# A change to a kernel

A Trainium2 kernel in Tile for eight cores. Each change is traced through the code before it is run; then its result is given, and at the end why.

## The inputs

From the reference program:

~~~python
D_MODEL = 1024
BATCH = 1
SEQ = 2048
DEPTH = 2
HEAD_DIM = 64
ATTN_W = D_MODEL // 2
N_Q_HEADS = ATTN_W // HEAD_DIM
N_KV_HEADS = N_Q_HEADS // 4
GQA_GROUP = N_Q_HEADS // N_KV_HEADS
KV_W = N_KV_HEADS * HEAD_DIM
CONV_W = D_MODEL // 4
CONV_HEADS = CONV_W // HEAD_DIM
CONV_K = 3
FFT_W = D_MODEL // 4
FFT_GROUP_DIM = 64
FFT_GROUPS = FFT_W // FFT_GROUP_DIM
MIX_W = ATTN_W + CONV_W + FFT_W
IN_SIZES = (ATTN_W, KV_W, KV_W, ATTN_W, CONV_W, CONV_W, CONV_W, CONV_W, FFT_W, FFT_W)
IN_W = sum(IN_SIZES)
GRID_W = 64
ROPE_THETA = 10000.0
ROPE_HALF = HEAD_DIM // 2
Q_BLOCK = 128
RMS_EPS = 1e-6
LN_EPS = 1e-5
DEEPNORM_ALPHA = (2 * DEPTH) ** 0.25
DEEPNORM_BETA = (8 * DEPTH) ** -0.25
ADA_SCALE = 0.1
kernel_name = "hybrid_parallel_heads_deepnorm_encoder"
_drawn_inputs = setup_float32
def setup_float32(seed: int = 0) -> dict:
    key = jax.random.key(0)
    ks = jax.random.split(key, 12)
    f32 = jnp.float32
    x = jax.random.normal(ks[0], (BATCH, SEQ, D_MODEL), f32)
    c = jax.random.normal(ks[1], (BATCH, D_MODEL), f32)
    w_ada = jax.random.normal(ks[2], (DEPTH, D_MODEL, 3 * D_MODEL), f32) * (D_MODEL ** -0.5) * ADA_SCALE
    b_ada = jax.random.normal(ks[3], (DEPTH, 3 * D_MODEL), f32) * 0.01
    w_in = jax.random.normal(ks[4], (DEPTH, D_MODEL, IN_W), f32) * (D_MODEL ** -0.5)
    q_gain = 1.0 + 0.05 * jax.random.normal(ks[5], (DEPTH, HEAD_DIM), f32)
    k_gain = 1.0 + 0.05 * jax.random.normal(ks[6], (DEPTH, HEAD_DIM), f32)
    conv_w = jax.random.normal(ks[7], (DEPTH, CONV_K, CONV_W), f32) * (CONV_K ** -0.5)
    f_mix = jax.random.normal(ks[8], (DEPTH, FFT_GROUPS, FFT_GROUP_DIM, FFT_GROUP_DIM), f32) * (FFT_GROUP_DIM ** -0.5)
    w_out = jax.random.normal(ks[9], (DEPTH, MIX_W, D_MODEL), f32) * (MIX_W ** -0.5) * DEEPNORM_BETA
    ln_g = 1.0 + 0.05 * jax.random.normal(ks[10], (DEPTH, D_MODEL), f32)
    ln_b = 0.01 * jax.random.normal(ks[11], (DEPTH, D_MODEL), f32)
    return {"x": x, "c": c, "w_ada": w_ada, "b_ada": b_ada, "w_in": w_in,
            "q_gain": q_gain, "k_gain": k_gain, "conv_w": conv_w, "f_mix": f_mix,
            "w_out": w_out, "ln_g": ln_g, "ln_b": ln_b}
def setup_float32(seed=0):
    import zlib
    import numpy as np
    out = dict(_drawn_inputs(seed))
    spreads = {}
    factors = {'b_ada': 8.0, 'q_gain': 8.0, 'k_gain': 8.0, 'ln_b': 3.952}
    for name, (base, spread) in spreads.items():
        noise = np.random.default_rng([zlib.crc32(name.encode()), seed]).standard_normal(out[name].shape)
        drawn = base * np.exp(spread * noise) if base else spread * noise
        out[name] = __import__('jax').numpy.asarray(drawn.astype(out[name].dtype))
    for name, factor in factors.items():
        out[name] = (out[name] * factor).astype(out[name].dtype)
    return out
def setup_inputs():
    return {k: jnp.asarray(v).astype(jnp.bfloat16) for k, v in setup_float32(0).items()}
~~~

## The kernel

This version passes the check below. Lines that stand in the diff are not repeated here, as marked.

~~~python
import numpy as np
import ml_dtypes
import concourse.bass as bass
from concourse import mybir
BF = mybir.dt.bfloat16
F16 = mybir.dt.float16
F32 = mybir.dt.float32
ALU = mybir.AluOpType
ACTF = mybir.ActivationFunctionType
AX = mybir.AxisListType
G8 = [list(range(8))]
SEQ, D = 2048, 1024
ALPHA = float(4 ** 0.25)
def input_shard_spec():
    eight = ("core_a", "core_b", "hbm")
    return {"x": (None, eight, None), "w_ada": (None, None, eight)}
def _tables():
    inv = 1.0 / (10000.0 ** (np.arange(0, 32, 2, dtype=np.float64) / 32))
    s = np.arange(SEQ)
    ra = (s // 64)[:, None] * inv
    ca = (s % 64)[:, None] * inv
    cos = np.concatenate([np.cos(ra), np.cos(ra), np.cos(ca), np.cos(ca)], 1)
    sin = np.concatenate([-np.sin(ra), np.sin(ra), -np.sin(ca), np.sin(ca)], 1)
    rope = np.stack([cos, sin], 1).reshape(8, 2, 128, 2, 64).transpose(0, 2, 1, 3, 4)
    rope = np.ascontiguousarray(rope.reshape(8, 128, 256)).astype(np.float32)
    n = np.arange(SEQ)
    dft = np.empty((8, 128, 16, 512), np.float32)
    for r in range(8):
        k = np.arange(256) + 256 * r
        ang = 2 * np.pi * ((n[:, None] * k[None, :]) % SEQ) / SEQ
        m = np.concatenate([np.cos(ang), np.sin(ang)], 1) / np.sqrt(SEQ)
        dft[r] = m.reshape(16, 128, 512).transpose(1, 0, 2)
    dft = dft.reshape(8, 128, 16 * 512).astype(ml_dtypes.bfloat16)
    c = np.arange(64)
    ang = 2 * np.pi * ((c[:, None] * c[None, :]) % 64) / 64
    chan = np.zeros((2, 128, 128), np.float32)
    for i in range(2):
        sl = slice(64 * i, 64 * i + 64)
        chan[0, sl, sl] = np.cos(ang) / 8 * 0.5
        chan[1, sl, sl] = -np.sin(ang) / 8 * 0.5
    chan = np.ascontiguousarray(chan.transpose(1, 0, 2)).reshape(128, 256).astype(ml_dtypes.bfloat16)
    mask = np.zeros((8, 128, 2, 8), np.float32)
    for r in range(8):
        if r > 0:
            mask[r, :, 0, r - 1] = 1
        if r < 7:
            mask[r, :, 1, r + 1] = 1
    mask = mask.reshape(8, 128, 16)
    ident = np.eye(128, dtype=np.float32)
    return rope, dft, chan, mask, ident
def kernel(tc, ins, outs):
    nc = tc.nc
    out = outs[0]
    rope_np, dft_np, chan_np, mask_np, ident_np = _tables()
    rope_d = nc.inline_tensor(rope_np, name="c_rope")
    dft_d = nc.inline_tensor(dft_np, name="c_dft")
    chan_d = nc.inline_tensor(chan_np, name="c_chan")
    mask_d = nc.inline_tensor(mask_np, name="c_mask")
    idb_d = nc.inline_tensor(ident_np.astype(ml_dtypes.bfloat16), name="c_idb")
    idh_d = nc.inline_tensor(ident_np.astype(np.float16), name="c_idh")
    pid = nc.sync.partition_id()
# ... lines 62 to 73 stand in the diff
        idb = cst.tile([128, 128], BF, name="idb")
        idh = cst.tile([128, 128], F16, name="idh")
        bc = cst.tile([60, 128], BF, name="bc")
# ... lines 77 to 83 stand in the diff
        chan = cst.tile([128, 2, 128], BF, name="chan")
# ... lines 85 to 149 stand in the diff
            nc.gpsimd.tensor_tensor(out=dst, in0=v[:, 0:n], in1=mhalf[:, 0:n], op=ALU.pow)
        def ln_norm(dst, src):
            st = wk.tile([128, 2, 6], F32, tag="st", name="st", bufs=4)
            mv = wk.tile([128, 2], F32, tag="mv", name="mv", bufs=4)
            rs = wk.tile([128, 1], F32, tag="rs", name="rs", bufs=4)
            for i in range(2):
                nc.vector.bn_stats(out=st[:, i, :], in_=src[:, i * 512:(i + 1) * 512])
            nc.vector.bn_aggr(out=mv[:], in_=st[:])
            rstd_of(rs[:], mv[:, 1:2], 1.0, 1e-5, 1)
            nc.vector.tensor_scalar(out=dst, in0=src, scalar1=mv[:, 0:1], scalar2=rs[:, 0:1], op0=ALU.subtract, op1=ALU.mult)
        for l in range(2):
            def wcols(j, a, b):
# ... lines 162 to 199 stand in the diff
                rs = wk.tile([128, 8], F32, tag="rsq", name="rsq")[:, 0:nh]
                xn_ = wk.tile([128, 8, 64], F16, tag="xnq", name="xnq")[:, 0:nh, :]
                t1 = wk.tile([128, 8, 64], F16, tag="t1", name="t1")[:, 0:nh, :]
                t2 = wk.tile([128, 8, 64], F16, tag="t2", name="t2")[:, 0:nh, :]
                nc.scalar.activation(sq, src, ACTF.Square)
                nc.vector.tensor_reduce(out=ss, in_=sq, axis=AX.X, op=ALU.add)
                rstd_of(rs, ss, 1.0 / 64, 1e-6, nh)
                nc.vector.tensor_tensor(out=xn_, in0=src, in1=rs.unsqueeze(2).to_broadcast([128, nh, 64]), op=ALU.mult)
                ct = tab[:, rt, i, 0, :].unsqueeze(1).to_broadcast([128, nh, 64])
                nc.vector.tensor_tensor(out=t1, in0=xn_, in1=ct, op=ALU.mult)
# ... lines 210 to 221 stand in the diff
            VU = cst.tile([128, 8, 776], BF, name="VU")
            em = cst.tile([128, 2, 2], BF, name="em")
# ... lines 224 to 254 stand in the diff
                i3 = cc.remote_dma_broadcast_einops(EA[:].rearrange("p r a b -> p r (a b)"), em[:].rearrange("p a b -> p (a b)"), remote_sem=cc.sems[2], repeat="R p f -> S p R f")
                cc.wait_inc(cc.sems[0], i1, acquire=[KA[:]])
                cc.wait_inc(cc.sems[1], i2, acquire=[VU[:]])
                cc.wait_inc(cc.sems[2], i3, acquire=[EA[:]])
            VA = VU[:, :, 0:264].rearrange("p r (t g f) -> p r t g f", t=2, g=2)
            UA = VU[:, :, 264:776].rearrange("p r (t f) -> p r t f", t=2)
            KAf = KA[:].rearrange("p r f -> p (r f)")
# ... lines 262 to 423 stand in the diff
                    cc.wait_inc(cc.sems[0], i1, acquire=[ya_[:]])
                nc.sync.dma_start(out=out[0].rearrange("(r t p) f -> t p r f", p=128, t=2)[rt][:, :, n * 512:(n + 1) * 512], in_=ya_[:])
~~~

## The check

Each version is built for the chip and then run in the instruction-level simulator with its race detector on. The run must end, and the outputs must be finite and agree with the reference within bounds. A version can fail by a data race, a semaphore race, a deadlock, NaN or inf, wrong values, a read of memory that it has not written, or a refusal by the build. The simulator fills memory that was never written with NaN and refuses most reads of bytes that still belong to an earlier tile. Tile gives a tile its slot at its first write; tiles of one tag take their slots in the order in which the code first writes them, while other ready work may be reordered; a deadlock over slots is found when the kernel is built.

## Change 1, to the kernel above

~~~diff
--- before.py
+++ after.py
@@ -62,12 +62,15 @@
     with (
         tc.sbuf_pool(name="cst", bufs=1) as cst,
         tc.sbuf_pool(name="wk", bufs=2) as wk,
-        tc.psum_pool(name="pm", bufs=3) as pm_,
+        tc.psum_pool(name="pm", bufs=2) as pm_,
+        tc.psum_pool(name="psm", bufs=1) as sm_,
         tc.psum_pool(name="ps", bufs=2) as ps_,
         tc.psum_pool(name="po", bufs=1) as po_,
     ):
-        def mm(dtype=F32, shape=(128, 512)):
+        def mm(dtype=F32, shape=(128, 2, 512)):
             return pm_.tile(list(shape), dtype, tag="mm", name="mm")
+        def sm(dtype=F32, shape=(128, 512)):
+            return sm_.tile(list(shape), dtype, tag="sm", name="sm")
         xs = [cst.tile([128, D], BF, name=f"x0_{rt}") for rt in range(2)]
         cT = cst.tile([128, 8], BF, name="cT")
         wada = [cst.tile([128, 8, 384], BF, name=f"wada{l}", tag="wada") for l in range(2)]
@@ -77,7 +80,7 @@
         rope = cst.tile([128, 2, 2, 64], F32, name="rope")
         mask = cst.tile([128, 2, 8], F32, name="mask")
         gains = cst.tile([128, 2, 2, 64], BF, name="gains")
-        COLS = [(512, 768), (2304, 2560), (1280, 2048), (0, 512), (768, 1280), (2048, 2304), (2560, 2816)]
+        COLS = [(512, 768), (2304, 2560), (1280, 1536), (1792, 2048), (0, 512), (768, 1280), (2048, 2304), (2560, 2816), (1536, 1792)]
         win = [[cst.tile([128, 8, b - a], BF, name=f"win{l}_{i}", tag=f"win{i}") for i, (a, b) in enumerate(COLS)] for l in range(2)]
         wout = [cst.tile([128, 8, D], BF, name=f"wout{l}", tag="wout") for l in range(2)]
         dft = cst.tile([128, 16, 512], BF, name="dft")
@@ -85,65 +88,79 @@
         fm = cst.tile([128, 2, 2, 128], BF, name="fm")
         lng = [cst.tile([128, D], BF, name=f"lng{l}", tag="lng") for l in range(2)]
         lnb = [cst.tile([128, D], BF, name=f"lnb{l}", tag="lnb") for l in range(2)]
-        ld = nc.sync.dma_start
+        lds = []
+        SYNC = mybir.DependencyInfo(mybir.DependencyClass.Sync, mybir.DependencyReason.DATA)
+        def ld(out, in_, **kw):
+            d = nc.sync.dma_start(out=out, in_=in_, **kw)
+            if len(lds) >= 3:
+                tc.add_manual_dep(d.ins, lds[-3].ins.name, SYNC, reason="keep the DMA queues short")
+            lds.append(d)
+            return d
+        lda = nc.scalar.dma_start
+        lda(out=cT[:], in_=ins["c"].rearrange("o (j p) -> p (o j)", p=128), allow_slow_non_contiguous=True)
+        lda(out=idb[:], in_=idb_d[:, :])
+        lda(out=bc[0:48, :], in_=ins["b_ada"].rearrange("l (t p) -> (l t) p", p=128))
+        lda(out=bc[48:60, :], in_=ins["conv_w"].rearrange("l j (t p) -> (l j t) p", p=128))
+        lda(out=idh[:], in_=idh_d[:, :])
+        ld(out=wada[0][:], in_=ins["w_ada"][0].rearrange("(j p) n -> p j n", p=128))
         for rt in range(2):
             ld(out=xs[rt][:], in_=ins["x"][0, rt * 128:(rt + 1) * 128, :])
-        ld(out=cT[:], in_=ins["c"].rearrange("o (j p) -> p (o j)", p=128), allow_slow_non_contiguous=True)
-        ld(out=wada[0][:], in_=ins["w_ada"][0].rearrange("(j p) n -> p j n", p=128))
-        ld(out=idb[:], in_=idb_d[:, :])
-        ld(out=bc[0:48, :], in_=ins["b_ada"].rearrange("l (t p) -> (l t) p", p=128))
-        ld(out=bc[48:60, :], in_=ins["conv_w"].rearrange("l j (t p) -> (l j t) p", p=128))
         wv = [ins["w_in"][l].rearrange("(j p) n -> p j n", p=128) for l in range(2)]
         def load_w(l, idx):
             for i in idx:
                 a, b = COLS[i]
                 ld(out=win[l][i][:], in_=wv[l][:, :, a:b])
+        ld(out=rope[:].rearrange("p a b c -> p (a b c)"), in_=rope_d[bass.ds(pid, 1), :, :].rearrange("o p f -> p (o f)"))
         load_w(0, [0, 1])
-        ld(out=rope[:].rearrange("p a b c -> p (a b c)"), in_=rope_d[bass.ds(pid, 1), :, :].rearrange("o p f -> p (o f)"))
-        ld(out=idh[:], in_=idh_d[:, :])
         for l in range(2):
             for i, nm in enumerate(("q_gain", "k_gain")):
-                nc.gpsimd.dma_start(out=gains[:, l, i, :], in_=ins[nm][l:l + 1, :].partition_broadcast(128).rearrange("p o f -> p (o f)"))
-        load_w(0, [2, 3])
+                lda(out=gains[:, l, i, :], in_=ins[nm][l:l + 1, :].partition_broadcast(128).rearrange("p o f -> p (o f)"))
+        load_w(0, [2, 3, 4])
         ld(out=mask[:].rearrange("p a b -> p (a b)"), in_=mask_d[bass.ds(pid, 1), :, :].rearrange("o p f -> p (o f)"))
-        load_w(0, [4, 5, 6])
-        ld(out=wada[1][:], in_=ins["w_ada"][1].rearrange("(j p) n -> p j n", p=128))
+        load_w(0, [5, 6, 7, 8])
         ld(out=chan[:].rearrange("p a b -> p (a b)"), in_=chan_d[:, :])
         nc.gpsimd.memset(fm[:], 0.0)
         for l in range(2):
             for g in range(4):
                 po = 64 * (g % 2)
                 ld(out=fm[po:po + 64, l, g // 2, po:po + 64], in_=ins["f_mix"][l, g])
-        ld(out=dft[:].rearrange("p a b -> p (a b)"), in_=dft_d[bass.ds(pid, 1), :, :].rearrange("o p f -> p (o f)"))
-        for l in range(2):
-            ld(out=wout[l][:], in_=ins["w_out"][l].rearrange("(j p) n -> p j n", p=128))
+        dftv = dft_d[bass.ds(pid, 1), :, :].rearrange("o p f -> p (o f)").rearrange("p (a b) -> p a b", b=512)
+        for i in range(4):
+            ld(out=dft[:, 4 * i:4 * i + 4, :], in_=dftv[:, 4 * i:4 * i + 4, :])
+        ld(out=wada[1][:], in_=ins["w_ada"][1].rearrange("(j p) n -> p j n", p=128))
+        def load_out(l):
+            for i in range(2):
+                ld(out=wout[l][:, 4 * i:4 * i + 4, :], in_=ins["w_out"][l, 512 * i:512 * i + 512, :].rearrange("(j p) n -> p j n", p=128))
             ld(out=lng[l][:], in_=ins["ln_g"][l:l + 1, :].partition_broadcast(128).rearrange("p o f -> p (o f)"))
             ld(out=lnb[l][:], in_=ins["ln_b"][l:l + 1, :].partition_broadcast(128).rearrange("p o f -> p (o f)"))
-        load_w(1, range(7))
+        load_out(0)
+        load_w(1, range(9))
+        load_out(1)
         mhalf = cst.tile([128, 16], F32, name="mhalf")
-        nc.gpsimd.memset(mhalf[:], -0.5)
+        nc.vector.memset(mhalf[:], -0.5)
         ones = cst.tile([128, 128], BF, name="ones")
         nc.vector.memset(ones[:], 1.0)
         modm = cst.tile([128, 2, 3], F32, name="modm")
-        moda = cst.tile([128, 8, 2, 3], F32, name="moda")
-        mod = cst.tile([128, 2, 24], F32, name="mod")
+        moda = [cst.tile([128, 8, 3], F32, name=f"moda{l}") for l in range(2)]
+        mod = [cst.tile([128, 24], F32, name=f"mod{l}") for l in range(2)]
         bct = cst.tile([128, 60], F32, name="bct")
-        pbt = mm(BF, (128, 60))
-        nc.tensor.transpose(pbt[:, :], bc[:, :], idb[0:60, 0:60])
-        nc.vector.tensor_copy(bct[:], pbt[:])
-        for l in range(2):
-            pmod = mm(F32, (128, 3))
+        def modulation(l):
+            pmod = sm(F32, (128, 3))
             for t in range(3):
                 for j in range(8):
                     nc.tensor.matmul(pmod[:, t:t + 1], wada[l][:, j, t * 128:(t + 1) * 128], cT[:, j:j + 1],
                                      start=(j == 0), stop=(j == 7))
-            nc.vector.tensor_copy(modm[:, l, :], pmod[:])
-            with tc.collective(replica_groups=G8, shared_outs=[moda[:]], sems=1) as cc:
-                i1 = cc.remote_dma_broadcast_einops(moda[:, :, l, :], modm[:, l, :], remote_sem=cc.sems[0], repeat="R p f -> S p R f")
-                cc.wait_inc(cc.sems[0], i1, acquire=[moda[:]])
-            nc.vector.tensor_tensor(out=mod[:, l, :].rearrange("p (r t) -> p r t", t=3), in0=moda[:, :, l, :],
+            nc.scalar.copy(modm[:, l, :], pmod[:])
+            with tc.collective(replica_groups=G8, shared_outs=[moda[l][:]], sems=1) as cc:
+                i1 = cc.remote_dma_broadcast_einops(moda[l][:], modm[:, l, :], remote_sem=cc.sems[0], repeat="R p f -> S p R f")
+                cc.wait_inc(cc.sems[0], i1, acquire=[moda[l][:]])
+            nc.vector.tensor_tensor(out=mod[l][:].rearrange("p (r t) -> p r t", t=3), in0=moda[l][:],
                                     in1=bct[:, l * 24:(l + 1) * 24].rearrange("p (r t) -> p r t", t=3), op=ALU.add)
-            nc.vector.tensor_scalar(out=mod[:, l, 8:16], in0=mod[:, l, 8:16], scalar1=1.0, scalar2=None, op0=ALU.add)
+            nc.vector.tensor_scalar(out=mod[l][:, 8:16], in0=mod[l][:, 8:16], scalar1=1.0, scalar2=None, op0=ALU.add)
+        modulation(0)
+        pbt = sm(BF, (128, 60))
+        nc.tensor.transpose(pbt[:, :], bc[:, :], idb[0:60, 0:60])
+        nc.scalar.copy(bct[:], pbt[:])
         def rstd_of(dst, src, scale, eps, n):
             v = wk.tile([128, 16], F32, tag="ve", name="ve", bufs=4)
             nc.vector.tensor_scalar(out=v[:, 0:n], in0=src, scalar1=scale, scalar2=eps, op0=ALU.mult, op1=ALU.add)
@@ -162,38 +179,24 @@
                 for i, (c, d) in enumerate(COLS):
                     if c <= a and b <= d:
                         return win[l][i][:, j, a - c:b - c]
-            hT = cst.tile([128, 8, 256], BF, name="hT")
-            for rt in range(2):
-                xn = wk.tile([128, D], BF, tag="xn", name="xn")
-                ln_norm(xn[:], xs[rt][:])
-                pt = mm(BF, (128, 8, 128))
-                for j in range(8):
-                    nc.tensor.transpose(pt[:, j, :], xn[:, j * 128:(j + 1) * 128], idb[:])
-                for j in range(8):
-                    o = hT[:, j, rt * 128:(rt + 1) * 128]
-                    if j % 2 == 0:
-                        nc.scalar.activation(o, pt[:, j, :], ACTF.Identity, bias=mod[:, l, j:j + 1], scale=mod[:, l, 8 + j:9 + j])
-                    else:
-                        nc.vector.tensor_scalar(out=o, in0=pt[:, j, :], scalar1=mod[:, l, 8 + j:9 + j], scalar2=mod[:, l, j:j + 1],
-                                                op0=ALU.mult, op1=ALU.add)
-            def proj_rows(ps, rt, a, b):
-                for j in range(8):
-                    nc.tensor.matmul(ps, hT[:, j, rt * 128:(rt + 1) * 128], wcols(j, a, b), start=(j == 0), stop=(j == 7))
-            def proj_cols(ps, a):
-                for j in range(8):
-                    nc.tensor.matmul(ps, wcols(j, a, a + 128), hT[:, j, :], start=(j == 0), stop=(j == 7))
-            tab = cst.tile([128, 2, 2, 2, 64], F16, name="tab")
+            tab = cst.tile([128, 2, 2, 2, 64], F16, name="tab", tag="tab", bufs=2)
             for rt in range(2):
                 for i in range(2):
                     sc = 0.125 if i == 0 else 1.0
                     nc.vector.scalar_tensor_tensor(out=tab[:, rt, i, 0, :], in0=rope[:, rt, 0, :], scalar=sc, in1=gains[:, l, i, :],
                                                    op0=ALU.mult, op1=ALU.mult)
-                    gsw = gains[:, l, i, :].rearrange("p (h s f) -> p h s f", h=2, s=2)
+                    gsw = gains[:, l, i, :].rearrange("p (h s f) -> p h s f", h=2, s=2)[:, :, ::-1, :]
                     tv = tab[:, rt, i, 1, :].rearrange("p (h s f) -> p h s f", h=2, s=2)
                     rv = rope[:, rt, 1, :].rearrange("p (h s f) -> p h s f", h=2, s=2)
-                    for s in range(2):
-                        nc.vector.scalar_tensor_tensor(out=tv[:, :, s, :], in0=rv[:, :, s, :], scalar=sc, in1=gsw[:, :, 1 - s, :],
-                                                       op0=ALU.mult, op1=ALU.mult)
+                    for h in range(2):
+                        nc.vector.scalar_tensor_tensor(out=tv[:, h], in0=rv[:, h], scalar=sc, in1=gsw[:, h], op0=ALU.mult, op1=ALU.mult)
+            hT = cst.tile([128, 8, 256], F16, name="hT")
+            def proj_rows(ps, rt, a, b):
+                for j in range(8):
+                    nc.tensor.matmul(ps, hT[:, j, rt * 128:(rt + 1) * 128], wcols(j, a, b), start=(j == 0), stop=(j == 7))
+            def proj_cols(ps, a):
+                for j in range(8):
+                    nc.tensor.matmul(ps, wcols(j, a, a + 128), hT[:, j, :], start=(j == 0), stop=(j == 7))
             def norm_rope(dst, src, rt, i, nh):
                 sq = wk.tile([128, 8, 64], F32, tag="sq", name="sq")[:, 0:nh, :]
                 ss = wk.tile([128, 8], F32, tag="ss", name="ss")[:, 0:nh]
@@ -210,12 +213,10 @@
                 xv = xn_.rearrange("p n (h s f) -> p n h s f", h=2, s=2)
                 t2v = t2.rearrange("p n (h s f) -> p n h s f", h=2, s=2)
                 sv = tab[:, rt, i, 1, :].rearrange("p (h s f) -> p h s f", h=2, s=2)
-                for s in range(2):
-                    for h in range(2):
-                        nc.vector.tensor_tensor(out=t2v[:, :, h, s, :], in0=xv[:, :, h, 1 - s, :],
-                                                in1=sv[:, h, s, :].unsqueeze(1).to_broadcast([128, nh, 16]), op=ALU.mult)
+                for h in range(2):
+                    nc.vector.tensor_tensor(out=t2v[:, :, h], in0=xv[:, :, h, ::-1, :],
+                                            in1=sv[:, h].unsqueeze(1).to_broadcast([128, nh, 2, 16]), op=ALU.mult)
                 nc.vector.tensor_tensor(out=dst, in0=t1, in1=t2, op=ALU.add)
-            kr = wk.tile([128, 2, 2, 64], F16, tag="kr", name="kr", bufs=1)
             km = cst.tile([128, 256], F16, name="km")
             KA = cst.tile([128, 8, 256], F16, name="KA")
             vu = cst.tile([128, 776], BF, name="vu")
@@ -224,31 +225,39 @@
             EA = cst.tile([128, 8, 2, 2], BF, name="EA")
             vm = vu[:, 0:264].rearrange("p (t g f) -> p t g f", t=2, g=2)
             um = vu[:, 264:776].rearrange("p (t f) -> p t f", t=2)
-            nc.vector.memset(vm[:, :, :, 64:66], 2.0)
-            pkv = mm(F32, (128, 2, 256))
+            nc.gpsimd.memset(vm[:, :, :, 64:66], 2.0)
             for rt in range(2):
-                proj_rows(pkv[:, rt, :], rt, 512, 768)
-            pk = mm(F16, (128, 256))
-            for rt in range(2):
-                norm_rope(kr[:, rt, :, :], pkv[:, rt, 0:128].rearrange("p (g f) -> p g f", g=2), rt, 1, 2)
-            nc.scalar.copy(vm[:, :, :, 0:64], pkv[:, :, 128:256].rearrange("p t (g f) -> p t g f", g=2))
-            for rt in range(2):
-                nc.tensor.transpose(pk[:, rt * 128:(rt + 1) * 128], kr[:, rt, :, :].rearrange("p g f -> p (g f)"), idh[:])
-            nc.vector.tensor_copy(km[:], pk[:])
-            pu = mm(F32, (128, 2, 256))
-            for rt in range(2):
-                proj_rows(pu[:, rt, :], rt, 2304, 2560)
-            nc.scalar.copy(um, pu[:])
+                xn = wk.tile([128, D], F16, tag="xn", name="xn")
+                ln_norm(xn[:], xs[rt][:])
+                pt = mm(F16, (128, 8, 128))
+                for j in range(8):
+                    nc.tensor.transpose(pt[:, j, :], xn[:, j * 128:(j + 1) * 128], idh[:])
+                for j in range(8):
+                    o = hT[:, j, rt * 128:(rt + 1) * 128]
+                    if j % 2 == 0:
+                        nc.scalar.activation(o, pt[:, j, :], ACTF.Identity, bias=mod[l][:, j:j + 1], scale=mod[l][:, 8 + j:9 + j])
+                    else:
+                        nc.vector.tensor_scalar(out=o, in0=pt[:, j, :], scalar1=mod[l][:, 8 + j:9 + j], scalar2=mod[l][:, j:j + 1],
+                                                op0=ALU.mult, op1=ALU.add)
+                pkv = mm(F32, (128, 512))
+                proj_rows(pkv[:, 0:256], rt, 512, 768)
+                kr = wk.tile([128, 2, 64], F16, tag="kr", name="kr")
+                norm_rope(kr[:], pkv[:, 0:128].rearrange("p (g f) -> p g f", g=2), rt, 1, 2)
+                nc.scalar.copy(vm[:, rt, :, 0:64], pkv[:, 128:256].rearrange("p (g f) -> p g f", g=2))
+                pk = sm(F16, (128, 128))
+                nc.tensor.transpose(pk[:], kr[:].rearrange("p g f -> p (g f)"), idh[:])
+                nc.scalar.copy(km[:, rt * 128:(rt + 1) * 128], pk[:])
+                proj_rows(pkv[:, 256:512], rt, 2304, 2560)
+                nc.scalar.copy(um[:, rt, :], pkv[:, 256:512])
             text = cst.tile([128, 2, 258], F32, name="text")
-            for ct in range(2):
-                pcu = mm(F32, (128, 256))
-                proj_cols(pcu[:], 1280 + ct * 128)
-                cu = wk.tile([128, 256], F32, tag="cu", name="cu")
-                nc.scalar.copy(cu[:], pcu[:])
-                pcc = mm(F32, (128, 256))
-                proj_cols(pcc[:], 1792 + ct * 128)
-                nc.vector.tensor_tensor(out=text[:, ct, 1:257], in0=pcc[:], in1=cu[:], op=ALU.mult)
-                nc.vector.tensor_copy(em[:, ct, :], text[:, ct, 1:257:255])
+            pc = mm(F32, (128, 2, 2, 256))
+            for i, base in enumerate((1280, 1792)):
+                for ct in range(2):
+                    proj_cols(pc[:, i, ct, :], base + ct * 128)
+            cu = wk.tile([128, 2, 256], F32, tag="cu", name="cu", bufs=1)
+            nc.scalar.copy(cu[:], pc[:, 0])
+            nc.vector.tensor_tensor(out=text[:, :, 1:257], in0=pc[:, 1], in1=cu[:], op=ALU.mult)
+            nc.gpsimd.tensor_copy(em[:], text[:, :, 1:257:255])
             with tc.collective(replica_groups=G8, shared_outs=[KA[:], VU[:], EA[:]], sems=3) as cc:
                 i1 = cc.remote_dma_broadcast_einops(KA[:], km[:], remote_sem=cc.sems[0], repeat="R p f -> S p R f")
                 i2 = cc.remote_dma_broadcast_einops(VU[:], vu[:], remote_sem=cc.sems[1], repeat="R p f -> S p R f")
@@ -262,162 +271,181 @@
             KX = [cst.tile([65, 2048], F16, name=f"KX{g}") for g in range(2)]
             for g in range(2):
                 nc.gpsimd.memset(KX[g][64:65, :], 1.0)
-            nc.vector.tensor_copy(KX[0][0:64, :], KAf[0:64, :])
-            ld(out=KX[1][0:64, :], in_=KAf[64:128, :])
-            qr = [cst.tile([128, 8, 66], F16, name=f"qr{rt}") for rt in range(2)]
-            QA = cst.tile([128, 2, 4, 128], F16, name="QA")
-            for rt in range(2):
-                pq = mm()
-                proj_rows(pq[:], rt, 0, 512)
-                norm_rope(qr[rt][:, :, 0:64], pq[:].rearrange("p (n f) -> p n f", n=8), rt, 0, 8)
-                pqa = mm(F16, (128, 4, 128))
-                for p in range(4):
-                    qp = wk.tile([128, 2, 64], F16, tag="qp", name="qp", bufs=4)
-                    nc.gpsimd.tensor_copy(qp[:], qr[rt][:, p:8:4, 0:64])
-                    nc.tensor.transpose(pqa[:, p, :], qp[:].rearrange("p a f -> p (a f)"), idh[:])
-                nc.scalar.copy(QA[:, rt], pqa[:])
             def gate(dst, ps, shape):
                 th = wk.tile([128, 512], BF, tag="th", name="th")[:, 0:shape]
                 nc.scalar.activation(th, ps, ACTF.Tanh, scale=0.5)
                 nc.vector.scalar_tensor_tensor(out=dst, in0=th, scalar=1.0, in1=ps, op0=ALU.add, op1=ALU.mult)
+            qr = [cst.tile([128, 8, 66], F16, name=f"qr{rt}") for rt in range(2)]
+            QA = cst.tile([128, 2, 4, 128], F16, name="QA")
             ga = [cst.tile([128, 512], BF, name=f"ga{rt}") for rt in range(2)]
             for rt in range(2):
-                pg = mm()
-                proj_rows(pg[:], rt, 768, 1280)
-                gate(ga[rt][:], pg[:], 512)
+                pq = mm()
+                proj_rows(pq[:, 0, :], rt, 0, 512)
+                norm_rope(qr[rt][:, :, 0:64], pq[:, 0, :].rearrange("p (n f) -> p n f", n=8), rt, 0, 8)
+                proj_rows(pq[:, 1, :], rt, 768, 1280)
+                gate(ga[rt][:], pq[:, 1, :], 512)
+                pqa = sm(F16, (128, 4, 128))
+                qp = wk.tile([128, 4, 2, 64], F16, tag="qp", name="qp", bufs=2)
+                nc.gpsimd.tensor_copy(qp[:], qr[rt][:, :, 0:64].rearrange("p (g n) f -> p n g f", g=2))
+                for p in range(4):
+                    nc.tensor.transpose(pqa[:, p, :], qp[:, p].rearrange("p a f -> p (a f)"), idh[:])
+                nc.scalar.copy(QA[:, rt], pqa[:])
+            nc.vector.tensor_copy(KX[0][0:64, :], KAf[0:64, :])
+            nc.sync.dma_start(out=KX[1][0:64, :], in_=KAf[64:128, :])
             yT = cst.tile([128, 8, 256], BF, name="yT")
             gf = cst.tile([128, 2, 256], BF, name="gf")
             cbg = cst.tile([128, 2, 256], F32, name="cbg")
-            for ct in range(2):
-                pg = mm(F32, (128, 256))
-                proj_cols(pg[:], 2560 + ct * 128)
-                gate(gf[:, ct, :], pg[:], 256)
-            for ct in range(2):
-                pg = mm(F32, (128, 256))
-                proj_cols(pg[:], 2048 + ct * 128)
-                gc = wk.tile([128, 256], F32, tag="gc", name="gc")
-                gate(gc[:], pg[:], 256)
-                pcb = mm(F32, (128, 256))
-                proj_cols(pcb[:], 1536 + ct * 128)
-                nc.vector.tensor_tensor(out=cbg[:, ct, :], in0=pcb[:], in1=gc[:], op=ALU.mult)
+            def col_gates():
+                pg = mm(F32, (128, 2, 2, 256))
+                for i, base in enumerate((2560, 2048)):
+                    for ct in range(2):
+                        proj_cols(pg[:, i, ct, :], base + ct * 128)
+                gate(gf[:].rearrange("p a b -> p (a b)"), pg[:, 0].rearrange("p a b -> p (a b)"), 512)
+                gc = wk.tile([128, 512], F32, tag="gc", name="gc", bufs=1)
+                gate(gc[:], pg[:, 1].rearrange("p a b -> p (a b)"), 512)
+                pcb = sm(F32, (128, 2, 256))
+                for ct in range(2):
+                    proj_cols(pcb[:, ct, :], 1536 + ct * 128)
+                nc.vector.tensor_tensor(out=cbg[:].rearrange("p a b -> p (a b)"), in0=pcb[:].rearrange("p a b -> p (a b)"), in1=gc[:], op=ALU.mult)
             ya = [cst.tile([128, 8, 64], BF, name=f"ya{rt}") for rt in range(2)]
             def pass1(rt, pp):
-                pmx = wk.tile([128, 4, 4], F32, tag="pmx", name="pmx")
+                pmx = wk.tile([128, 2, 2, 4], F32, tag="pmx", name="pmx")
                 for p in (2 * pp, 2 * pp + 1):
                     for c in range(4):
+                        s1 = mm()
                         for g in range(2):
-                            s1 = mm()
-                            nc.tensor.matmul(s1[:], QA[64 * g:64 * g + 64, rt, p, :], KAf[64 * g:64 * g + 64, c * 512:(c + 1) * 512], start=True, stop=True)
-                            nc.vector.tensor_reduce(out=pmx[:, 2 * g + p % 2, c:c + 1], in_=s1[:], axis=AX.X, op=ALU.max)
+                            nc.tensor.matmul(s1[:, g, :], QA[64 * g:64 * g + 64, rt, p, :], KAf[64 * g:64 * g + 64, c * 512:(c + 1) * 512], start=True, stop=True)
+                        nc.vector.tensor_reduce(out=pmx[:, :, p % 2, c], in_=s1[:], axis=AX.X, op=ALU.max)
+                        yield
                 for g in range(2):
                     h0 = 4 * g + 2 * pp
-                    nc.vector.tensor_reduce(out=qr[rt][:, h0:h0 + 2, 64], in_=pmx[:, 2 * g:2 * g + 2, :], axis=AX.X, op=ALU.max, negate=True)
-            def pass2(rt, pp, g):
-                h0 = 4 * g + 2 * pp
-                pqx = mm(F16, (128, 256))
-                for i in range(2):
-                    nc.tensor.transpose(pqx[0:65, i * 128:(i + 1) * 128], qr[rt][:, h0 + i, 0:65], idh[:])
-                qx = wk.tile([65, 256], F16, tag="qx", name="qx", bufs=4)
-                nc.scalar.copy(qx[:], pqx[0:65, :])
-                po = po_.tile([128, 2, 65], F32, tag="po", name="po")
-                for kg in range(4):
-                    s2 = ps_.tile([128, 4, 256], F32, tag="s2", name="s2")
-                    for i in range(4):
-                        kt = kg * 4 + i
-                        nc.tensor.matmul(s2[:, i, :], KX[g][:, kt * 128:(kt + 1) * 128], qx[:], start=True, stop=True)
-                    pT = wk.tile([128, 4, 256], F16, tag="pT", name="pT", bufs=4)
-                    nc.scalar.activation(pT[:], s2[:], ACTF.Exp)
-                    for i in range(4):
-                        kt = kg * 4 + i
-                        for h in range(2):
-                            nc.tensor.matmul(po[:, h, :], pT[:, i, h * 128:(h + 1) * 128], VA[:, kt // 2, kt % 2, g, 0:65],
-                                             start=(kt == 0 and h == 0), stop=(kt == 15), skip_group_check=True)
-                rl = wk.tile([128, 2], F32, tag="rl", name="rl", bufs=4)
-                nc.vector.reciprocal(rl[:], po[:, :, 64])
-                for i in range(2):
-                    h = h0 + i
-                    nc.vector.scalar_tensor_tensor(out=ya[rt][:, h, :], in0=po[:, i, 0:64], scalar=rl[:, i:i + 1], in1=ga[rt][:, h * 64:(h + 1) * 64],
-                                                   op0=ALU.mult, op1=ALU.mult)
+                    nc.vector.tensor_reduce(out=qr[rt][:, h0:h0 + 2, 64], in_=pmx[:, g], axis=AX.X, op=ALU.max, negate=True)
+            def pass2(rt, pp):
+                for g in range(2):
+                    h0 = 4 * g + 2 * pp
+                    pqx = sm(F16, (128, 256))
+                    for i in range(2):
+                        nc.tensor.transpose(pqx[0:65, i * 128:(i + 1) * 128], qr[rt][:, h0 + i, 0:65], idh[:])
+                    qx = wk.tile([65, 256], F16, tag="qx", name="qx", bufs=4)
+                    nc.scalar.copy(qx[:], pqx[0:65, :])
+                    po = po_.tile([128, 2, 65], F32, tag="po", name="po")
+                    for kg in range(8):
+                        s2 = ps_.tile([128, 2, 256], F32, tag="s2", name="s2")
+                        for i in range(2):
+                            kt = kg * 2 + i
+                            nc.tensor.matmul(s2[:, i, :], KX[g][:, kt * 128:(kt + 1) * 128], qx[:], start=True, stop=True)
+                        pT = wk.tile([128, 2, 256], F16, tag="pT", name="pT", bufs=6)
+                        nc.scalar.activation(pT[:], s2[:], ACTF.Exp)
+                        for i in range(2):
+                            kt = kg * 2 + i
+                            for h in range(2):
+                                nc.tensor.matmul(po[:, h, :], pT[:, i, h * 128:(h + 1) * 128], VA[:, kt // 2, kt % 2, g, 0:65],
+                                                 start=(kt == 0 and h == 0), stop=(kt == 15), skip_group_check=True)
+                        if kg % 2 == 1:
+                            yield
+                    rl = wk.tile([128, 2], F32, tag="rl", name="rl", bufs=4)
+                    nc.vector.reciprocal(rl[:], po[:, :, 64])
+                    for i in range(2):
+                        h = h0 + i
+                        nc.vector.scalar_tensor_tensor(out=ya[rt][:, h, :], in0=po[:, i, 0:64], scalar=rl[:, i:i + 1], in1=ga[rt][:, h * 64:(h + 1) * 64],
+                                                       op0=ALU.mult, op1=ALU.mult)
+            def zipped(a, b):
+                a, b = iter(a), iter(b)
+                live = [a, b]
+                while live:
+                    for it in list(live):
+                        try:
+                            next(it)
+                        except StopIteration:
+                            live.remove(it)
             def fourier():
                 for ct in range(2):
-                    pab = mm()
+                    pab = sm()
                     for kt in range(16):
                         nc.tensor.matmul(pab[:], UA[:, kt // 2, kt % 2, ct * 128:(ct + 1) * 128], dft[:, kt, :], start=(kt == 0), stop=(kt == 15))
                     ab = wk.tile([128, 512], BF, tag="ab", name="ab")
                     nc.scalar.copy(ab[:], pab[:])
-                    pcs = mm(F32, (128, 2, 128))
+                    pf = sm(F32, (128, 256))
                     for i in range(2):
-                        nc.tensor.matmul(pcs[:, i, :], chan[:, i, :], fm[:, l, ct, :], start=True, stop=True)
-                    cs = wk.tile([128, 2, 128], BF, tag="cs", name="cs")
-                    nc.vector.tensor_copy(cs[:], pcs[:])
-                    pf = mm(F32, (128, 256))
-                    for i in range(2):
-                        nc.tensor.matmul(pf[:], cs[:, i, :], ab[:, i * 256:(i + 1) * 256], start=(i == 0), stop=(i == 1))
+                        nc.tensor.matmul(pf[:], cs[:, i, ct, :], ab[:, i * 256:(i + 1) * 256], start=(i == 0), stop=(i == 1))
                     nc.vector.tensor_tensor(out=yT[:, 6 + ct, :], in0=pf[:], in1=gf[:, ct, :], op=ALU.mult)
+            cs = cst.tile([128, 2, 2, 128], BF, name="cs")
+            def chan_mats():
+                pcs = sm(F32, (128, 2, 256))
+                for i in range(2):
+                    nc.tensor.matmul(pcs[:, i, :], chan[:, i, :], fm[:, l].rearrange("p a b -> p (a b)"), start=True, stop=True)
+                nc.scalar.copy(cs[:].rearrange("p i c f -> p i (c f)"), pcs[:])
             def conv():
                 hm = wk.tile([128, 2, 2, 8], F32, tag="hm", name="hm")
                 for sd in range(2):
-                    nc.vector.tensor_tensor(out=hm[:, sd], in0=EA[:, :, :, 1 - sd].rearrange("p r c -> p c r"),
+                    nc.gpsimd.tensor_tensor(out=hm[:, sd], in0=EA[:, :, :, 1 - sd].rearrange("p r c -> p c r"),
                                             in1=mask[:, sd, :].unsqueeze(1).to_broadcast([128, 2, 8]), op=ALU.mult)
                     nc.vector.tensor_reduce(out=text[:, :, 257 * sd], in_=hm[:, sd], axis=AX.X, op=ALU.add)
                 cw = cst.tile([128, 6], F32, name="cw")
-                nc.vector.tensor_scalar(out=cw[:], in0=bct[:, 48 + 6 * l:54 + 6 * l], scalar1=0.5, scalar2=None, op0=ALU.mult)
+                nc.gpsimd.tensor_scalar(out=cw[:], in0=bct[:, 48 + 6 * l:54 + 6 * l], scalar1=0.5, scalar2=0.0, op0=ALU.mult, op1=ALU.add)
                 for ct in range(2):
-                    a = wk.tile([128, 256], F32, tag="cva", name="cva")
-                    nc.vector.tensor_scalar(out=a[:], in0=text[:, ct, 0:256], scalar1=cw[:, ct:ct + 1], scalar2=None, op0=ALU.mult)
-                    for j in (1, 2):
-                        nc.vector.scalar_tensor_tensor(out=a[:], in0=text[:, ct, j:j + 256], scalar=cw[:, 2 * j + ct:2 * j + ct + 1], in1=a[:],
-                                                       op0=ALU.mult, op1=ALU.add)
-                    nc.vector.tensor_tensor(out=yT[:, 4 + ct, :], in0=a[:], in1=cbg[:, ct, :], op=ALU.mult)
-            g1 = cst.tile([128, D], F32, name="g1")
-            def gate_row():
+                    a = [wk.tile([128, 256], F32, tag=f"cva{j}", name="cva", bufs=1) for j in range(3)]
+                    for j in range(3):
+                        nc.gpsimd.tensor_scalar(out=a[j][:], in0=text[:, ct, j:j + 256], scalar1=cw[:, 2 * j + ct:2 * j + ct + 1], scalar2=0.0,
+                                                op0=ALU.mult, op1=ALU.add)
+                    nc.gpsimd.tensor_tensor(out=a[0][:], in0=a[0][:], in1=a[1][:], op=ALU.add)
+                    nc.gpsimd.tensor_tensor(out=a[0][:], in0=a[0][:], in1=a[2][:], op=ALU.add)
+                    nc.gpsimd.tensor_tensor(out=yT[:, 4 + ct, :], in0=a[0][:], in1=cbg[:, ct, :], op=ALU.mult)
+            def gate_out():
+                g1 = cst.tile([128, D], BF, name="g1")
                 for n in range(2):
-                    pg = mm()
+                    pg = sm()
                     for j in range(4):
                         dg = wk.tile([128, 128], BF, tag="dg", name="dg")
                         t = 16 + n * 4 + j
-                        nc.vector.tensor_scalar(out=dg[:], in0=idb[:], scalar1=mod[:, l, t:t + 1], scalar2=None, op0=ALU.mult)
+                        nc.gpsimd.tensor_scalar(out=dg[:], in0=idb[:], scalar1=mod[l][:, t:t + 1], scalar2=0.0, op0=ALU.mult, op1=ALU.add)
                         nc.tensor.matmul(pg[:, j * 128:(j + 1) * 128], ones[:], dg[:], start=True, stop=True)
-                    nc.vector.tensor_scalar(out=g1[:, n * 512:(n + 1) * 512], in0=pg[:], scalar1=1.0, scalar2=None, op0=ALU.add)
-            x1 = [cst.tile([128, D], BF, name=f"x{l + 1}_{rt}", tag=f"x{(l + 1) % 2}_{rt}") for rt in range(2)]
+                    nc.scalar.activation(g1[:, n * 512:(n + 1) * 512], pg[:], ACTF.Copy, bias=1.0)
+                for j in range(8):
+                    nc.gpsimd.tensor_tensor(out=wout[l][:, j, :], in0=wout[l][:, j, :], in1=g1[:], op=ALU.mult)
+            x1 = [cst.tile([128, D], F16, name=f"x{l + 1}_{rt}") for rt in range(2)]
             def finish(rt):
-                pt = mm(BF, (128, 4, 128))
+                pt = sm(BF, (128, 4, 128))
                 yf = ya[rt][:].rearrange("p h f -> p (h f)")
                 for j in range(4):
                     nc.tensor.transpose(pt[:, j, :], yf[:, j * 128:(j + 1) * 128], idb[:])
-                nc.vector.tensor_copy(yT[:, 0:4, rt * 128:(rt + 1) * 128], pt[:])
+                nc.scalar.copy(yT[:, 0:4, rt * 128:(rt + 1) * 128], pt[:])
                 z = wk.tile([128, D], F32, tag="z", name="z")
+                pz = mm()
                 for n in range(2):
                     sl = slice(n * 512, (n + 1) * 512)
-                    pz = mm()
-                    for j in range(8):
-                        nc.tensor.matmul(pz[:], yT[:, j, rt * 128:(rt + 1) * 128], wout[l][:, j, sl], start=(j == 0), stop=(j == 7))
-                    nc.vector.tensor_tensor(out=z[:, sl], in0=pz[:], in1=g1[:, sl], op=ALU.mult)
-                    nc.vector.scalar_tensor_tensor(out=z[:, sl], in0=xs[rt][:, sl], scalar=ALPHA, in1=z[:, sl], op0=ALU.mult, op1=ALU.add)
-                zn = wk.tile([128, D], BF, tag="zn", name="zn")
+                    for j in (4, 5, 6, 7, 0, 1, 2, 3):
+                        nc.tensor.matmul(pz[:, n, :], yT[:, j, rt * 128:(rt + 1) * 128], wout[l][:, j, sl], start=(j == 4), stop=(j == 3))
+                    nc.vector.scalar_tensor_tensor(out=z[:, sl], in0=xs[rt][:, sl], scalar=ALPHA, in1=pz[:, n, :], op0=ALU.mult, op1=ALU.add)
+                zn = wk.tile([128, D], F16, tag="zn", name="zn")
                 ln_norm(zn[:], z[:])
                 nc.vector.tensor_tensor(out=zn[:], in0=zn[:], in1=lng[l][:], op=ALU.mult)
-                nc.vector.tensor_tensor(out=x1[rt][:], in0=zn[:], in1=lnb[l][:], op=ALU.add)
-            pass1(0, 0)
-            pass1(0, 1)
-            pass2(0, 0, 0)
-            pass2(0, 0, 1)
+                if l == 0:
+                    nc.vector.tensor_tensor(out=x1[rt][:], in0=zn[:], in1=lnb[l][:], op=ALU.add)
+                else:
+                    xb = cst.tile([128, D], BF, name=f"xo{rt}", tag=f"x0_{rt}")
+                    nc.vector.tensor_tensor(out=xb[:], in0=zn[:], in1=lnb[l][:], op=ALU.add)
+                    x1[rt] = xb
+            for _ in pass1(0, 0):
+                pass
+            chan_mats()
+            col_gates()
+            zipped(pass2(0, 0), pass1(0, 1))
             fourier()
             conv()
-            gate_row()
-            pass1(1, 0)
-            pass2(0, 1, 0)
-            pass2(0, 1, 1)
+            gate_out()
+            zipped(pass2(0, 1), pass1(1, 0))
             finish(0)
-            pass1(1, 1)
-            for pp in range(2):
-                for g in range(2):
-                    pass2(1, pp, g)
+            zipped(pass2(1, 0), pass1(1, 1))
+            if l == 0:
+                modulation(1)
+            for _ in pass2(1, 1):
+                pass
             finish(1)
             xs = x1
         for rt in range(2):
             for n in range(2):
-                tag = ("win3", "win4", "dft", "wout")[2 * rt + n]
+                tag = ("win4", "win5", "dft", "wout")[2 * rt + n]
                 ya_ = cst.tile([128, 8, 512], BF, name=f"yall{rt}{n}", tag=tag)
                 with tc.collective(replica_groups=G8, shared_outs=[ya_[:]], sems=1) as cc:
                     i1 = cc.remote_dma_broadcast_einops(ya_[:], xs[rt][:, n * 512:(n + 1) * 512], remote_sem=cc.sems[0], repeat="R p f -> S p R f")
~~~

### Trace

1. The hunks in order:
- Pools: `pm` goes to bufs=2 with a default shape `(128, 2, 512)`, a new pool `psm` has bufs=1 and tag `sm`, and `ps` and `po` keep their bufs.
- `COLS`: seven ranges become nine, tags `win0` to `win8`.
- Loads: `ld` becomes a wrapper that adds a Sync dependency on the load three earlier; small loads go to `lda` on the scalar queue; `dft` and `wout` load in pieces.
- Setup: `mhalf` is set on VectorE; `moda` and `mod` become one tile per layer; the modulation code becomes `modulation(l)`, called before the `pbt` transpose and the `bct` copy.
- Layer head: `tab` has bufs=2 and reversed slices; `hT` is F16; the norm, K, V and U work runs per `rt`.
- Convolution inputs: `pc`, `cu` and `text` are batched; `em` is copied on GpSimd.
- Attention: `pass1` and `pass2` become generators joined by `zipped`; `s2` shrinks to `[128, 2, 256]`; `pT` has bufs=6.
- Tail: `chan_mats`, `col_gates`, `conv` on GpSimd, `gate_out` scaling `wout[l]` in place, F16 `x1`, `xo` on tags `x0_0` and `x0_1`, and final tags `win4` and `win5`.

2. PSUM banks. A `mm` tile is at most 2 × 512 × 4 = 4096 bytes, two banks, and two slots take 4. `sm` at 2048 bytes takes 1. `s2` is 2 × 256 × 4 = 2048 bytes, and two slots take 2. `po` takes 1. The sum is 8, which is what the Trainium skill (PSUM page) gives per partition. Each matmul output stays in one bank: `s1[:, g, :]`, `pq[:, 1, :]` and `pz[:, n, :]` are 512 fp32 each. This fits exactly.

3. SBUF bytes per partition, rounding each small tile to 32.
- `cst` up to `lnb`: x0 4096, cT 32, wada 6144, idb, idh and bc 768, rope 1024, mask 64, gains 512, win 2816 × 16 = 45056, wout 16384, dft 16384, chan 512, fm 1024, lng and lnb 4096, together 96096.
- The setup tiles add 992. `tab` 2048 and `hT` 4096 give 103232. `km` to `EA` add 18688, giving 121920.
- `text` 2080, KX 8192, qr 2112, QA 2048, ga 2048, yT 4096, gf 1024, cbg 2048, ya 2048, cs 1024, cw 32 and g1 2048 give 150720. The four `x1`/`x2` names add 8192, giving 158912.
- `wk`: sq 4096, xnq, t1 and t2 6144, xn 4096, kr 512, cu 2048, qp 2048, th 2048, gc 2048, qx 2048, pT 6144, ab 2048, cva 3072, dg 512, z 8192, zn 4096, together 49152, with small tiles near 1408.
- The total is 209472 against 208 KiB = 212992, so about 3500 bytes remain. The SBUF page calls 208 KiB approximate, so this closes on a thin margin.

4. Column ranges. `wcols` needs one entry with `c <= a and b <= d`. The bases 1280, 1536, 1792, 2048 and 2560 plus `ct * 128`, and the row ranges 512–768, 2304–2560, 0–512 and 768–1280, each fall inside one entry. `win4` is (0, 512) and `win5` is (768, 1280): 8 × 512 × 2 = 8192 bytes each, equal to a `yall` tile. This closes.

5. Modulation. The question is who writes `bct` before it is read. The tile is created by `bct = cst.tile([128, 60], F32, name="bct")`, which writes nothing. Inside `modulation(l)` the last but one instruction is `nc.vector.tensor_tensor(out=mod[l][:]..., in0=moda[l][:], in1=bct[:, l * 24:(l + 1) * 24]...`. The order of calls is `modulation(0)`, then `pbt = sm(BF, (128, 60))`, then the transpose, then `nc.scalar.copy(bct[:], pbt[:])`.

6. Tracing the trip l = 0: `pmod` gets 24 matmuls, `modm[:, 0, :]` is copied, the broadcast fills `moda[0]`, and the add reads `bct[:, 0:24]`. The sole writer of `bct` comes later in the code. Dependencies are taken from the access history in code order, so the copy can only be ordered after this read (a write after a read), never before it. No earlier instruction writes these bytes: `bc` is loaded by `lda`, but `bc` is another tile. The old code transposed and copied `bct` before its modulation loop; the new code moved the loop body ahead. The read therefore meets a tile without a first write, hence without a written slot. `modulation(1)` runs later, during layer 0, after the copy, so only layer 0 is hit.

7. Would the values merely be wrong? A tile gets its slot at its first write, so the read has no valid contents at all. If it reached the simulator, the unwritten fill is NaN, and `mod[0]` would pass it to every column of `hT`. The root event stays the read before the write.

8. Load chain. Each `ld` waits on `lds[-3]`. `load_w(1, range(9))` waits for the layer 0 tiles of the same tags, whose readers are in layer 0. Layer 0 uses no `ld` any more, since the KX copy is `nc.sync.dma_start`, so no layer 0 reader waits on a layer 1 load through the chain. `wada[1]` precedes `load_out(0)` in the chain and waits for the reads of `modulation(0)` only. No cycle is visible.

9. `sm` at one slot. `pmod`, `pbt`, `pk`, `pqa`, `pcs`, `pcb`, `pqx`, `pab`, `pf`, `pg` and `pt` are each drained by a copy or an elementwise read before the next first write in code order. `pab` is copied to `ab` before `pf` is written, and in `col_gates` the `gc` work reads `pg`, a `mm` tile, so `pcb` waits on nothing that needs `sm`. This closes.

10. Zipped passes. `pass1(rt, pp)` writes column 64 of heads 2pp, 2pp+1, 4+2pp and 5+2pp after its 8 yields; `zipped` resumes it to StopIteration, so the final reduces run. `pass2(0, 0)` follows the full `pass1(0, 0)`; `pass2(0, 1)` follows the zip holding `pass1(0, 1)`; the same holds for rt = 1. In `pmx`, `[g, p % 2, c]` reduces over c to the two heads of `h0:h0 + 2`. This closes.

11. Operands. GpSimd touches `hm`, `text`, `cw`, `cva`, `dg`, `qp`, `em` and `wout`, all in SBUF, as the PSUM page requires of that engine. `t2v[:, :, h]` and its inputs have three free dimensions, within the three 3-D patterns that the Trainium skill (DVE scalar operands page) gives for `tensor_tensor`. Whether the builder takes `::-1` is not settled by printed lines; the step it yields is a plain negative element step.

12. `gate_out` scales `wout[l]` after its load and before the matmuls of `finish`, in code order, and `ACTF.Copy` with bias 1.0 makes 1 + gate, matching the old `g1`. `pz` starts at j = 4 and stops at j = 3, the first and last of its list. These close.

13. Ranking. The read of `bct` in `modulation(0)` before its only writer is certain on every schedule and is met near the start. The reversed slice and the 3.5 KiB space margin are only possible trouble. The forecast is a read of memory that was never written, with NaN or a build stop as the other ways it might be reported.

Verdict before the run: it reads memory that it has not written, or goes out of bounds (chance of passing: 3 in 100).

### Result

The version read memory that it had not written, or went out of bounds.

~~~text
concourse.bass_interp.WorkerFailure: Worker process crashed during simulation: 2 (exit code 1), 3 (exit code 1), 5 (exit code 1), 6 (exit code 1), 7 (exit code 1)
Worker 2 raised RuntimeError: Attempt to read data for sbuf tensor bct_216 (id: 51) accessed memory that's uninitialized
(The other workers' errors are in this exception's `raised`, and on stderr.)
~~~

## Trying a fix

Steps 5 and 6 found this. Worker 2's uninitialized `bct_216` is `bct`, read by the add in `modulation(0)` before `nc.scalar.copy(bct[:], pbt[:])`, its only writer. The repair puts `modulation(0)` after that copy. No other printed tile shows the same slip.

~~~diff
--- before.py
+++ after.py
@@ -158,8 +158,8 @@
                                     in1=bct[:, l * 24:(l + 1) * 24].rearrange("p (r t) -> p r t", t=3), op=ALU.add)
             nc.vector.tensor_scalar(out=mod[l][:, 8:16], in0=mod[l][:, 8:16], scalar1=1.0, scalar2=None, op0=ALU.add)
-        modulation(0)
         pbt = sm(BF, (128, 60))
         nc.tensor.transpose(pbt[:, :], bc[:, :], idb[0:60, 0:60])
         nc.scalar.copy(bct[:], pbt[:])
+        modulation(0)
         def rstd_of(dst, src, scale, eps, n):
             v = wk.tile([128, 16], F32, tag="ve", name="ve", bufs=4)
~~~

The copy now writes all 60 columns of `bct` before the add reads 24 of them. `pbt` takes the one `sm` slot first and the copy frees it for `pmod`, so no slot cycle arises, and no space is added. The build already accepted the reversed slices and the SBUF total. What remains is a fault hidden behind the early stop: a race in the new orders, or rounding from the BF `g1` and the scaled `wout`. Neither seems likely. Chance of passing: 80 in 100.

The patched version passed the check.

The run confirms that the patched version passes the check: the read of `bct` meets written bytes, and the cast, slot and race doubts in the forecast did not come true there. It was not run on a chip. The patch cures the fault and keeps the rest of the change. The first `pmod` now waits for the one `sm` slot that `pbt` holds, where `pbt` waited for `pmod` before, though only the add needs `bct`. The transpose and copy could also stand just before that add, for l = 0.

## Why change 1 failed

The deciding rule rests on the code and the message: dependencies follow the order in which the code issues accesses, so a copy issued later can only be placed behind this read.

In the kernel before the change, the transpose and the copy stood ahead of the `for l in range(2)` loop, which protected the add.

A chip would be harmed too: nothing orders the copy ahead of the add, so `mod[0]` would be formed from whatever SBUF held instead of the bias from `b_ada`.

The trace in hindsight. Steps 5 and 6 decided it.

Step 9 holds where it says that each `sm` tile is drained "before the next first write in code order". Only its words "`pcb` waits on nothing that needs `sm`" are too strong: `psm` has bufs=1, so the first write of `pcb` must wait for `pcs` to be copied to `cs`. `chan_mats`, called just before, issues that copy, so no deadlock follows.

Step 7 is wrong where it says that a read which reached the simulator would pass NaN on to `hT`: the read did reach the simulator, which refused it at once, as step 13's main forecast had it.

Step 8 is wrong where it says that "no layer 0 reader waits on a layer 1 load through the chain". The load of `lng[0]` stands three after that of `wada[1]` and so waits for it, and `finish` reads `lng[0]` in layer 0. This closes no cycle, because `modulation(0)`, whose reads `wada[1]` waits for, needs neither `lng[0]` nor any later load.

The patched version's pass settles the open doubts on `::-1`, on the space margin and on the load chain, for the simulator and the build.

To carry over. When a block is turned into a function and its call is moved, list each tile that the body reads without having written it itself, and check that the write of the bytes read still comes before that read in code order.
